# A change to a kernel

A Trainium2 kernel in raw Bass. Each change is traced through the code before it is run; then its result is given, and at the end why.

## The inputs

From the reference program:

~~~python
D_MODEL = 1024
BATCH = 1
SEQ = 1024
DEPTH = 1
DEC_BATCH = 8
DEC_SEQ = 8
PAST_LEN = 2048
PAGE_SIZE = 128
D_ATTN = D_MODEL // 2
D_CONV = D_MODEL - D_ATTN
HEAD_DIM = 64
N_HEADS = D_ATTN // HEAD_DIM
N_KV_HEADS = 2
KV_DIM = N_KV_HEADS * HEAD_DIM
WINDOW = 128
BLOCK = 128
CONV_WIDTH = 31
CONV_GROUPS = 8
MEM_LEN = 256
MEM_HEADS = 4
MEM_HEAD_DIM = D_MODEL // MEM_HEADS
N_GROUPS = 4
EXPERTS_PER_GROUP = 8
N_EXPERTS = N_GROUPS * EXPERTS_PER_GROUP
TOP_K = 2
D_EXPERT = D_MODEL // 4
D_IN = D_ATTN + 2 * KV_DIM + 2 * D_CONV
EPS = 1e-6
NEG_INF = -1e30
kernel_name = 'hymba_swa_conformer_hmoe_step'
~~~

The reference program's inputs, by name, type and shape:

~~~text
x_prompt: float32 [1, 1024, 1024]
x_sample: float32 [8, 8, 1024]
cache_swa_k: float32 [1, 8, 128, 2, 64]
cache_swa_v: float32 [1, 8, 128, 2, 64]
state_conv: float32 [1, 8, 30, 512]
cache_mem_k: float32 [1, 8, 256, 4, 256]
cache_mem_v: float32 [1, 8, 256, 4, 256]
mem_prompt: float32 [1, 256, 1024]
norm_mix_g: float32 [1, 1024]
w_in: float32 [1, 1024, 1792]
q_norm_g: float32 [1, 64]
k_norm_g: float32 [1, 64]
attn_sinks: float32 [1, 8]
conv_dw_w: float32 [1, 31, 512]
conv_dw_b: float32 [1, 512]
conv_ln_g: float32 [1, 512]
conv_ln_b: float32 [1, 512]
w_out: float32 [1, 1024, 1024]
norm_xa_g: float32 [1, 1024]
norm_mem_g: float32 [1, 1024]
w_mq: float32 [1, 1024, 1024]
w_mk: float32 [1, 1024, 1024]
w_mv: float32 [1, 1024, 1024]
mq_norm_g: float32 [1, 256]
mk_norm_g: float32 [1, 256]
w_mo: float32 [1, 1024, 1024]
norm_ffn_g: float32 [1, 1024]
w_router_group: float32 [1, 1024, 4]
b_router_group: float32 [1, 4]
w_router_expert: float32 [1, 1024, 32]
b_router_expert: float32 [1, 32]
w_exp_gate: float32 [1, 32, 1024, 256]
w_exp_up: float32 [1, 32, 1024, 256]
w_exp_down: float32 [1, 32, 256, 1024]
~~~

## The kernel

This version passes the check below. Parts that the changes do not touch are left out, as marked.

~~~python
import numpy as np
import concourse.bass as bass
from concourse import mybir
from contextlib import ExitStack
D = 1024
DC = D // 128
SEQ, DEC_B, DEC_T = 1024, 8, 8
NS = DEC_B * DEC_T
NTOK = SEQ + NS
HEADS, HD, KVH = 8, 64, 2
CONV, TAPS = 512, 31
CC = CONV // 128
PAST = TAPS - 1
DIN = 512 + 2 * 128 + 2 * CONV
MEM, MH, MHD = 256, 4, 256
NG, EPG = 4, 8
NE, FE = 32, 256
NT = 9
OVER = 16
NSLOT = NE + OVER
NB = NE + 1
# ... lines 22 to 27 stand in the diff
CONSTS = [("ident", 128), ("mean", 128), ("dist", 256), ("dist_s", 772), ("tri", 128), ("ones", 128),
          ("iota", 128), ("tri33", 33), ("tok", NT), ("thr", 8), ("o16", OVER)]
CAT = {}
_at = 0
for _n, _w in CONSTS:
    CAT[_n] = (_at, _at + _w)
    _at += _w
NCONST = _at
def shape_constants():
# ... lines 37 to 58 left out
    put("iota", np.tile(p[None, :], (128, 1)))
    put("tri33", (np.arange(32)[:, None] < np.arange(33)[None, :]) * 1.0)
    tok = np.zeros((128, NT))
# ... lines 62 to 65 left out
    put("thr", np.tile(128.0 * np.arange(1, 9)[None, :], (128, 1)))
    put("o16", np.tile(np.arange(OVER)[None, :], (128, 1)))
    return c
def rows_of(s):
    return NS if s == 0 else 128
def build(nc, i, o):
# ... lines 72 to 75 left out
    X = mybir.AxisListType.X
    ctx = ExitStack()
    with ctx:
# ... lines 79 to 82 left out
        W = sb("W", 38912)
        RIN, ROUT, RMQ, RMO = 0, 14336, 22528, 30720
        G = sb("G", 12800)
# ... lines 86 to 94 left out
        LG = sb("LG", NT * 36)
        WR = sb("WR", DC * 36)
        gates = sb("gates", 2 * NT)
        idxs = sb("idxs", 4, i32)
        rows_i = sb("rows_i", PASSES * 2 * NT, i32)
        idx_i = sb("idx_i", NSLOT, i32)
        eid_i = sb("eid_i", OVER + 1, i32)
        mhalf = sb("mhalf", 1)
        st = sb("st", 96)
        def view(base, off, *dims):
            n = int(np.prod(dims))
            v = base[:, off:off + n]
            if len(dims) == 2:
                return v.rearrange("p (a b) -> p a b", a=dims[0])
            if len(dims) == 3:
                return v.rearrange("p (a b c) -> p a b c", a=dims[0], b=dims[1])
            if len(dims) == 4:
                return v.rearrange("p (a b c d) -> p a b c d", a=dims[0], b=dims[1], c=dims[2])
            return v
# ... lines 114 to 121 left out
        XR = [view(G, 4096 + 1024 * r, D) for r in range(4)]
# ... lines 123 to 162 left out
        SQ2 = view(W, ROUT + 5120, D)
        MKB = [view(W, RIN + 2048 * r, 2, D) for r in range(2)]
        MVB = [view(W, RIN + 4096 + 2048 * r, 2, D) for r in range(2)] + MKB
        MKTB = [view(W, RIN + 8192 + 2048 * r, DC, MEM) for r in range(2)]
        QP2 = view(W, RIN + 12288, DEC_B, DC, 32)
# ... lines 168 to 196 stand in the diff
        WD = [view(W, a + 4096, 2, D) for a in SLOT]
        ZG = [view(W, ROUT + 1024 * r, D) for r in range(2)]
        HG = [view(W, ROUT + 2048 + 1024 * r, DC, 128) for r in range(2)]
        YB = [view(W, ROUT + 4096 + 1024 * r, D) for r in range(2)]
        EB = [view(W, ROUT + 6144 + 256 * r, FE) for r in range(2)]
        AB = [view(W, ROUT + 6656 + 256 * r, FE) for r in range(2)]
        AT = [view(W, ROUT + 7168 + 256 * r, 2, 128) for r in range(2)]
        XS = [view(G, a, D) for a in (0, 1024, 2048, 3072, 8192)] + [XR[s % 4] for s in range(5, NT)]
        CY = [view(W, a + 1024 * r, D) for a in (12288, 28672, 36864) for r in range(2)]
        B = [ctx.enter_context(nc.psum_tensor(f"bank{k}", [128, 512], f32)) for k in range(8)]
        x1_d = nc.dram_tensor("x1_scratch", [NTOK, D], f32).ap()
        x2_d = nc.dram_tensor("x2_scratch", [NTOK, D], f32).ap()
# ... lines 209 to 212 left out
        def tok_rows(t, s):
            return t[SEQ:NTOK, :] if s == 0 else t[(s - 1) * 128:s * 128, :]
# ... lines 215 to 220 left out
        M = {n: sem(n) for n in """c_in small_in wmk_in wmv_in win_in wout_in wmq_in wmo_in dist_in wr_in skv_in rconst_in
            moved_out vec_tdone vec_ready mhalf_ready mean_eps
            x_sq x_rs z_ready zt_done ht_ready
            mk_done mv_done mk_sq mk_ssq mk_rs mk_normed mkn_ready mv_ready mkt_done mktA_ready mktD_ready mem_out
            pq_done pub_done qn_ready kn_ready v_ready kvu_out
            ub_sig u_ready qT_done uT_done kT_done qT_ready uT_ready kT_ready
            skt_done skt_ready qp2_zero qp2_ready sst_done sst_ready
            sc_done s_ready nm_ready s_exp p_ready ptA_done ptD_done ptA_ready ptD_ready pvA_done pvD_done otA_ready ot2D_ready
# ... lines 229 to 237 stand in the diff
            "q2_ssq": ("qk_ssq", 2 + 2 * NT),
# ... lines 239 to 261 left out
            "mkbA_ready": ("skt_ready", 2),
# ... lines 263 to 273 stand in the diff
            "over_e": ("gu_exp", NB),
            "over_at": ("at_done", NB),
            "over_atr": ("at_ready", NB),
# ... lines 277 to 282 stand in the diff
        for name, first in ALIAS.items():
# ... lines 284 to 293 left out
        def bc(ap, n, axis):
            if axis == 2:
                return ap[:, :, None].to_broadcast([ap.shape[0], ap.shape[1], n])
            return ap[:, None, :].to_broadcast([ap.shape[0], n, ap.shape[1]])
# ... lines 298 to 308 left out
        def spread_pt(mt, b):
            dst = PTP[:, 2 * mt:2 * mt + 2, b, :].rearrange("p g (h q) -> p g h q", h=MH)[:, :, :, DEC_T * b:DEC_T * b + DEC_T]
# ... lines 311 to 321 left out
        def _(sp):
            kc = i["consts"]
# ... lines 324 to 367 left out
            for it in range(NT + 2):
# ... lines 369 to 405 left out
                if s3 == 6 or s3 == 7:
                    s = s3 - 6
                    sp.wait_ge(x1_out[s], 32)
                    sp.dma_start(XR[s][0:rows_of(s), :], tok_rows(x1_d, s)).then_inc(x1_in[s], 16)
# ... lines 410 to 415 left out
                sp.dma_start(MKB[b % 2], i["cache_mem_k"][0, b].rearrange("(h p) e d -> p h (e d)", p=128)).then_inc(mk_in[b % 2], 16)
# ... lines 417 to 422 stand in the diff
                    if s3 <= 4:
                        sp.wait_ge(x2_out[s3 % 4], 16 * (s3 // 4 + 1))
                    sp.dma_start(tok_rows(z3_d, s3), Z3[0:rows_of(s3), :]).then_inc(M["z3_out"], 16)
                if 2 <= it + 2 < NT:
                    k = (it + 2) % 4
                    if it + 2 == 3:
                        sp.wait_ge(x1_out[3], 32)
                    sp.dma_start(XR[k], tok_rows(x1_d, it + 2)).then_inc(x1_in[k], 16)
# ... lines 431 to 438 left out
                if 0 <= s2 < NT:
                    sp.wait_ge(M["x2_ready"], AFTER["x2_ready"] + 2 * s2 + 2)
                    if s2 <= 4:
                        sp.dma_start(tok_rows(x2_d, s2), XR[s2 % 4][0:rows_of(s2), :]).then_inc(x2_out[s2 % 4], 16)
# ... lines 443 to 446 left out
                if s1 == NT - 1:
                    sp.wait_ge(M["mq_done"], AFTER["mq_done"] + 2 * NT)
# ... lines 449 to 463 stand in the diff
                store_y(n)
                if n + 4 < NE:
                    load_expert(sp, n + 4, n % 4, wexp_in[n % 4])
                elif n + 4 == NE:
                    first = sp.value_load(eid_i[0:1, 0:1], min_val=0, max_val=NE - 1)
                    load_expert(sp, first, 0, wexp_in[0])
            total = sp.value_load(eid_i[0:1, OVER:OVER + 1], min_val=0, max_val=OVER)
# ... lines 471 to 477 left out
            for s in range(NT):
                sp.wait_ge(M["cy_used"], 2 * NT * (PASSES - 1) + 2 * s + 2)
                dst = o["y_s"].rearrange("b t d -> (b t) d") if s == 0 else o["y_p"][0, (s - 1) * 128:s * 128, :]
# ... lines 481 to 486 left out
        def _(pool):
# ... lines 488 to 546 left out
            pool.wait_ge(M["route_ready"], 1)
            pool.wait_ge(M["z3_out"], 16 * NT)
            for n in range(2):
                gather(idx_i[:, n:n + 1], zg_in[n], ZG[n])
            for n in range(NB - 2):
                pool.wait_ge(M["zt4_done"], 2 * n + 2)
                gather(idx_i[:, n + 2:n + 3], zg_in[n % 2], ZG[n % 2])
# ... lines 554 to 560 stand in the diff
            for n in range(NB - 2, NE):
                for q in comb_at(n):
                    gather_y(q)
            pool.wait_ge(zg_in[0], 16 * (NE // 2 + 1))
            pool.wait_ge(M["zt4_done"], 2 * NB)
            total = pool.value_load(eid_i[0:1, OVER:OVER + 1], min_val=0, max_val=OVER)
            with pool.Fori(1, OVER) as n:
                with pool.If(total > n):
                    pool.tensor_copy(idxs[:, 0:1], idx_i[:, bass.ds(n + NE, 1)]).then_inc(M["idx_copied"], 1)
                    pool.wait_ge(M["idx_copied"], n)
                    pool.sem_inc(M["gather_go"], 1)
# ... lines 572 to 578 left out
        def _(pe):
# ... lines 580 to 786 left out
            def turn_memory(b):
                pe.wait_ge(mk_in[b % 2], 16 * (b // 2 + 1))
                for mt in range(2):
                    for half, (got, done) in enumerate((("mkbA_ready", "mkb_tA"), ("mkbD_ready", "mkb_tD"))):
                        if b:
                            pe.wait_ge(M[got], AFTER[got] + 2 * b + mt - 1)
                        bank = B[(4 if mt == 0 else 0) + half]
                        for c in range(4):
# ... lines 795 to 803 stand in the diff
                        pe.wait_ge(M["pt2A_ready"], AFTER["pt2A_ready"] + s1 - 1)
# ... lines 805 to 853 left out
                if 0 <= s2 < NT:
# ... lines 855 to 857 left out
                    for mt in range(2):
# ... lines 859 to 861 left out
                        else:
# ... lines 863 to 868 stand in the diff
# ... lines 869 to 882 left out
                    else:
                        for c in range(DC):
                            for mt in range(2):
# ... lines 886 to 892 stand in the diff
                        for c in range(4):
# ... lines 894 to 899 stand in the diff
# ... lines 900 to 902 left out
                if 0 <= s2 < NT:
                    if s2 == 0:
                        pe.wait_ge(M["wmo_in"], 64)
# ... lines 906 to 928 stand in the diff
# ... lines 929 to 941 left out
            def expert_step(n):
                p = n % 2
                if n + 1 < NB:
                    pe.wait_ge(M["hg_ready"], n * 2 + 4)
                    pe.wait_ge(wexp_in[(n + 1) % 4], ((n + 1) // 4 + 1) * 48)
                    if n:
                        pe.wait_ge(M["ab_ready"], n)
                    gate_up((n + 1) % 4, 1 - p).then_inc(M["gu_done"], 1)
                if n + 2 < NB:
# ... lines 951 to 960 stand in the diff
                for mm in down(n % 4, p):
                    mm.then_inc(M["dn_done"], 1)
            pe.wait_ge(M["route_ready"], 1)
            for mm in turn_rows(0, 0, zg_in[0], 16):
                mm.then_inc(M["zt4_done"], 1)
            pe.wait_ge(M["hg_ready"], 2)
            pe.wait_ge(wexp_in[0], 48)
            gate_up(0, 0).then_inc(M["gu_done"], 1)
# ... lines 969 to 992 left out
        def _(act):
# ... lines 994 to 1018 left out
            for it in range(NT + 2):
# ... lines 1020 to 1094 left out
                if s1 < NT:
                    nxt = s1 + 1
# ... lines 1097 to 1115 left out
            for it in range(NT + 2):
# ... lines 1117 to 1128 left out
                if 0 <= s2 < NT:
# ... lines 1130 to 1143 left out
                    if s2 == 0:
                        act.wait_ge(M["ptp_zero"], 1)
                        for b in range(4):
                            dst, src = spread_pt(0, b)
# ... lines 1148 to 1150 left out
                        dst, src = gather_ot(0)
# ... lines 1152 to 1157 left out
                if s1 < NT:
                    n1 = rows_of(s1)
                    act.wait_ge(M["zt_done"], 2 * (s1 + NT + 3))
                    for half in range(2):
                        act.wait_ge(M["mq_done"], AFTER["mq_done"] + 2 * s1 + half + 1)
                        act.activation(Z[0:n1, 512 * half:512 * half + 512], B[4 + half][0:n1, :], ACT.Square).then_inc(M["q2_sq"], 1)
                if s1 + 1 < NT:
                    nxt = s1 + 1
                    act.wait_ge(x1_in[nxt % 4], 16 * (nxt // 4 + 1))
# ... lines 1167 to 1178 stand in the diff
                act.activation(EB[p], B[2 + p][:, 0:FE], ACT.Silu).then_inc(M["gu_exp"], 1)
                act.wait_ge(M["at_done"], n + 1)
                act.activation(AT[p], B[4 + p][:, 0:256].rearrange("p (c t) -> p c t", c=2), ACT.Copy).then_inc(M["at_ready"], 1)
                if n >= 2:
                    act.wait_ge(y_out[p], (n // 2) * 16)
                act.wait_ge(M["dn_done"], n * 2 + 1)
                act.activation(YB[p][:, 0:512], B[6][:, :], ACT.Copy).then_inc(M["yb_readyA"], 1)
# ... lines 1186 to 1198 left out
        def _(dve):
            steps = [0]
            def link(ins):
                steps[0] += 1
                ins.then_inc(M["dve"], 1)
                dve.wait_ge(M["dve"], steps[0])
# ... lines 1205 to 1244 left out
                dve.tensor_tensor(MK_N, MK_N, bc(GMK, MH, 1), ALU.mult).then_inc(M["mkn_ready"], 1)
                dve.wait_ge(M["mkt_done"], 2 * m + 2)
                dve.tensor_copy(MKT[:, 4:8, m * 128:(m + 1) * 128], B[7][:, :].rearrange("p (c t) -> p c t", c=4)).then_inc(M["mktD_ready"], 1)
# ... lines 1248 to 1265 left out
            for it in range(NT + 2):
# ... lines 1267 to 1395 left out
                if 0 <= s3:
                    xr = XR[(s3 + 2) % 4]
                    for half in range(2):
                        dve.wait_ge(M["wo_done"], 2 * s3 + half + 1)
                        cols = slice(512 * half, 512 * half + 512)
                        dve.tensor_tensor(xr[0:n3, cols], B[half][0:n3, :], xr[0:n3, cols], ALU.add).then_inc(M["x1_ready"], 1)
                if 0 <= s2 < NT:
                    conv_taps(s2, CUTS[6], CC * TAPS)
                    if s2 + 1 < NT:
                        dve.wait_ge(M["conv_tap"], CC * TAPS * (s2 + 1))
                        if s2 == 0:
# ... lines 1407 to 1415 stand in the diff
                    take_hT(s1 + NT + 2, n1, V_XA)
                if 0 <= s2 < NT:
# ... lines 1418 to 1425 left out
                    if s2 == 0:
# ... lines 1427 to 1431 left out
                        for b in range(DEC_B):
                            for mt in range(2):
                                dve.wait_ge(M["mkb_tD"], AFTER["mkb_tD"] + 2 * b + mt + 1)
# ... lines 1435 to 1441 stand in the diff
                        dve.wait_ge(M["z3_out"], 16 * s3)
                        dve.wait_ge(M["z3t_done"], 2 * s3)
                    dve.tensor_scalar(Z3[0:n3, :], XR[s3 % 4][0:n3, :], st[0:n3, 41:42], None, ALU.mult).then_inc(M["z3_ready"], 1)
                if 0 <= s2 < NT:
                    if s2 == 0:
# ... lines 1447 to 1454 left out
                        for b in range(4):
                            dst, src = spread_pt(1, b)
# ... lines 1457 to 1461 left out
                        dst, src = gather_ot(1)
                        dve.tensor_copy(dst, src).then_inc(M["ot2D_ready"], 1)
                    else:
# ... lines 1465 to 1469 left out
                        dve.wait_ge(M["dve"], steps[0])
                        dve.tensor_scalar(st[0:n2, 50:54], st[0:n2, 42:46], -MSCALE, None, ALU.mult).then_inc(M["nm2_ready"], 1)
                        dve.wait_ge(M["s2_exp"], AFTER["s2_exp"] + 4 * s2 + 4)
                        link(dve.reciprocal(st[0:n2, 82:86], st[0:n2, 58:62]))
                        dve.tensor_tensor(S2[0:n2, :, :], S2[0:n2, :, :], bc(st[0:n2, 82:86], MEM, 2), ALU.mult).then_inc(M["p2_ready"], 1)
                        dve.wait_ge(M["pt2D_done"], AFTER["pt2D_done"] + s2 + 1)
# ... lines 1476 to 1491 stand in the diff
                    dve.tensor_tensor(LG[0:n3, 36 * s3:36 * s3 + 36], B[2][0:n3, 0:36], br_bc[0:n3, :], ALU.add).then_inc(M["lg_ready"], 1)
                if s1 < NT:
# ... lines 1494 to 1496 left out
                    dve.tensor_reduce(st[0:n1, 32:36], Z[0:n1, :].rearrange("p (h d) -> p h d", h=MH), X, ALU.add).then_inc(M["q2_ssq"], 1)
                    dve.wait_ge(M["q2_ssq"], AFTER["q2_ssq"] + s1 + 1)
                    if s1 + 1 < NT:
                        norm_z(s1 + NT + 3, rows_of(s1 + 1), XR[(s1 + 1) % 4])
                    dve.wait_ge(M["q2_rs"], AFTER["q2_rs"] + s1 + 1)
                    if s1:
                        dve.wait_ge(M["q2T_done"], AFTER["q2T_done"] + 2 * s1)
# ... lines 1504 to 1605 stand in the diff
                    dve.tensor_tensor(buf[:, 4 * half:4 * half + 4, :], B[half][:, :].rearrange("p (c t) -> p c t", c=4), gain(V_FFN + 4 * half, 4), ALU.mult).then_inc(ready, 1)
            def activate(p, e, a):
                return dve.tensor_tensor(a, B[2 + p][:, FE:2 * FE], e, ALU.mult)
            def combine(q):
# ... lines 1610 to 1613 left out
                if q:
                    dve.wait_ge(M["cy_used"], q)
                dve.scalar_tensor_tensor(XS[s][0:n, :], CY[q % CRING][0:n, :], gm[0:n, at:at + 1], XS[s][0:n, :],
                                         ALU.mult, ALU.add).then_inc(M["cy_used"], 1)
            def expert_step(n):
                p = n % 2
                dve.wait_ge(M["gu_exp"], n + 1)
                if n >= 2:
                    dve.wait_ge(M["at_done"], n - 1)
# ... lines 1623 to 1629 stand in the diff
                    take_rows(None, HG[p], M["zt4_done"], n * 2 + 5, M["hg_ready"])
                if n >= 2:
# ... lines 1632 to 1637 stand in the diff
                expert_step(n)
            total = dve.value_load(eid_i[0:1, OVER:OVER + 1], min_val=0, max_val=OVER)
            with dve.Fori(1, OVER) as n:
                with dve.If(total > n):
                    take_rows(None, HG[0], M["over_t"], n * 2 + (2 * NB - 1), M["over_h"])
                    dve.wait_ge(M["over_e"], AFTER["over_e"] + n)
                    activate(0, EB[0], AB[0]).then_inc(M["ab_ready"], 1)
                    dve.wait_ge(y_out[0], n * 16 + 8 * NE)
# ... lines 1646 to 1657 left out
def kernel(**inputs):
# ... lines 1659 to 1668 left out
    i["consts"] = nc.dram_tensor("in_consts", (128, NCONST), f32, kind="ExternalInput").ap()
# ... lines 1670 to 1674 left out
~~~

## The check

Each version is built for the chip and then run in the instruction-level simulator with its race detector on. The run must end, and the outputs must be finite and agree with the reference within bounds. A version can fail by a data race, a semaphore race, a deadlock, NaN or inf, wrong values, a read of memory that it has not written, or a refusal by the build. The simulator fills memory that was never written with NaN and refuses most reads of bytes that still belong to an earlier tile.

## Change 1, to the kernel above

~~~diff
--- before.py
+++ after.py
@@ -22,6 +22,7 @@
 PASSES, PER_PASS = 4, 8
 CRING = 6
 PAD_TOK, PAD_ROW = 4096.0, 60000.0
+OVER_AT = 5
 EPS = 1e-6
 MASKED = 1e30
 SCALE, MSCALE = HD ** -0.5, MHD ** -0.5
@@ -168,29 +169,33 @@
         S2S = view(W, ROUT, 2, MEM)
         OS = view(W, ROUT + 512, 2, MHD)
         PTP = view(W, ROUT + 3072, 4, 4, 128)
-        SQ3 = view(W, ROUT + 6144, D)
-        RC = G[:, 0:NCONST - CAT["tri"][0]]
+        RC = W[:, ROUT + 7680:ROUT + 7680 + NCONST - CAT["tri"][0]]
         def rc(name):
             lo = CAT[name][0] - CAT["tri"][0]
             return RC[:, lo:lo + CAT[name][1] - CAT[name][0]]
         tri, ones, iota, tri33, tok, thr, o16 = (rc(n) for n in ("tri", "ones", "iota", "tri33", "tok", "thr", "o16"))
-        _r = [512]
+        LG3 = view(LG, 0, NT, 36)
+        _t = [ROUT + 6144]
+        def tt(*dims):
+            v = view(W, _t[0], *dims)
+            _t[0] += int(np.prod(dims))
+            return v
+        down8, T_TOP, T_KEY, T_OG, T_SEL, T_O = tt(8), tt(4), tt(EPG), tt(NG), tt(EPG), tt(2, EPG)
+        RO, RP3, RM, RR, RQ, IDXA = tt(2, NE), tt(2, NE), tt(NE), tt(2, 128), tt(2, NE), tt(NE)
+        assert _t[0] <= ROUT + 7680 and NCONST - CAT["tri"][0] <= 450
+        RA = view(W, ROUT + 8130, NE)
+        _r = [0]
         def rt(*dims):
             v = view(G, _r[0], *dims)
             _r[0] += int(np.prod(dims))
             return v
-        down8, R_M1, R_M2, RT9, R_T9, R_PG, R_E2 = rt(8), rt(NT), rt(NT), rt(NT), rt(NT), rt(NT), rt(NT)
-        R_OG, R_K4, R_EG = rt(NT, NG), rt(NT, NG), rt(NT, NG)
-        R_SEL, R_T8, R_K8, R_O1, R_O2 = (rt(NT, EPG) for _ in range(5))
-        RO, RP3 = rt(2 * NT, NE), rt(2 * NT, NE)
-        RM3, RA3 = rt(NT, NE), rt(NT, NE)
-        RM, RA = RM3.rearrange("p t e -> p (t e)"), RA3.rearrange("p t e -> p (t e)")
-        RTOT, R_CNT, R_GT, ROV, RBASE = rt(NE), rt(1), rt(8), rt(128), rt(33)
+        R_T9, R_PG, R_E2, R_EG = rt(NT), rt(NT), rt(NT), rt(NT, NG)
+        R_CNT, R_GT, ROV, RBASE = rt(1), rt(8), rt(128), rt(33)
         R_RANK, R_EXP, R_BASE, R_FL, R_ROW = (rt(2 * NT) for _ in range(5))
-        RG8, RE3, R_EID = rt(2 * NT, 8), rt(OVER, NE), rt(OVER)
+        RE2, RG8, RE3, R_EID = rt(2 * NT, NE), rt(2 * NT, 8), rt(OVER, NE), rt(OVER)
         R_GE, R_PM = rt(PASSES + 1, 2 * NT), rt(PASSES, 2 * NT)
         assert _r[0] <= 4096
-        RR, RQ = view(G, 9216, 2 * NT, 128), view(G, 11520, 2 * NT, NSLOT)
+        RRO, RQO = view(G, 9216, 2 * NT, 128), view(G, 11520, 2 * NT, OVER)
         gm = dwT[:, 0:PASSES * 2 * NT]
         SLOT = [0, 6144, RMQ, RMO]
         WGU = [view(W, a, DC, 2 * FE) for a in SLOT]
@@ -229,9 +234,9 @@
             conv_tap halo ln1_done xc_ready ln_sq ln_diag ln3_done ln2_done lnr_ready ln_rs v_act ln_sig ct_ready wo_done x1_ready
             mkb_used mvb_used ptp_zero os_ready oT_done
             z3_sq z3_rs z3_ready z3_out z3t_done h3_ready rt_done lg_ready
-            r_arg r_exp ex_chain r_pref route_ready
-            idx_copied gather_go zt4_done hg_ready gu_done gu_exp ab_ready at_done at_ready dn_done yb_readyA yb_readyD
-            comb_ready cy_used xs_in y_done dve""".split()}
+            r_tot r_cnt r_ov r_base r_arg route_ready over_ready
+            idx_copied zt4_done hg_ready gu_done gu_exp ab_ready at_done at_ready dn_done yb_readyA yb_readyD
+            cy_used xs_in y_done dve""".split()}
         AFTER, ALIAS = {}, {}
         for name, (first, count) in {
             "q2_sq": ("qk_sq", 4 + 2 * NT),
@@ -263,11 +268,6 @@
             "mkb_tA": ("skt_done", 2),
             "mkb_tD": ("sst_done", 2),
             "mkbD_ready": ("halo", NT - 1),
-            "r_mask": ("r_arg", 2),
-            "r_ov": ("r_arg", 3),
-            "r_rows": ("r_arg", 4),
-            "r_base": ("r_pref", 1),
-            "r_table": ("r_pref", 2),
             "over_t": ("zt4_done", 2 * NB),
             "over_h": ("hg_ready", 2 * NB),
             "over_gu": ("gu_done", NB),
@@ -277,6 +277,13 @@
             "over_dn": ("dn_done", 2 * NB),
             "over_yA": ("yb_readyA", NB),
             "over_yD": ("yb_readyD", NB),
+            "gather_go": ("mhalf_ready", 1),
+            "r_hot": ("mk_normed", 4),
+            "r_rank": ("mkt_done", 4),
+            "r_rows": ("mkn_ready", 2),
+            "r_acc": ("mktD_ready", 2),
+            "r_table": ("vec_tdone", 1),
+            "r_exp": ("sst_ready", 2),
         }.items():
             AFTER[name] = count
             ALIAS[name] = first
@@ -417,6 +424,7 @@
             for it in range(NT + 2):
                 s1, s2, s3 = it, it - 1, it - 2
                 if it == 0:
+                    sp.dma_start(RC, kc[:, CAT["tri"][0]:NCONST]).then_inc(M["rconst_in"], 16)
                     sp.wait_ge(x1_out[2], 48)
                 if s3 >= 0:
                     sp.wait_ge(M["z3_ready"], s3 + 1)
@@ -449,15 +457,12 @@
                     load_expert(sp, 2, 2, wexp_in[2])
             sp.wait_ge(M["mo_done"], AFTER["mo_done"] + 2 * NT)
             load_expert(sp, 3, 3, wexp_in[3])
-            r0 = CAT["tri"][0]
-            sp.wait_ge(M["x2_ready"], AFTER["x2_ready"] + 2 * NT)
-            sp.dma_start(RC, kc[:, r0:NCONST]).then_inc(M["rconst_in"], 16)
             def store_y(n):
                 sp.wait_ge(M["yb_readyA"], n + 1)
                 sp.wait_ge(M["yb_readyD"], n + 1)
                 g = min(n // PER_PASS, PASSES - 1)
                 sp.dma_start(y_d[g][(n - PER_PASS * g) * 128:(n - PER_PASS * g + 1) * 128, :], YB[n % 2]).then_inc(y_out[n % 2], 16)
-            sp.wait_ge(M["comb_ready"], 1)
+            sp.wait_ge(M["over_ready"], 1)
             for s in range(5):
                 sp.dma_start(XS[s][0:rows_of(s), :], tok_rows(x2_d, s)).then_inc(M["xs_in"], 16)
             for n in range(NB):
@@ -554,7 +559,7 @@
                 for q in comb_at(n):
                     if q % (2 * NT) == 0:
                         g = q // (2 * NT)
-                        pool.wait_ge(M["comb_ready"], 1)
+                        pool.wait_ge(M["over_ready"], 1)
                         for p in range(2):
                             pool.wait_ge(y_out[p], 16 * (PER_PASS // 2) * (g + 1))
                     gather_y(q)
@@ -795,9 +800,22 @@
                             k = 4 * half + c
                             mm = pe.transpose(bank[:, c * 128:(c + 1) * 128], MKB[b % 2][:, mt, k * 128:(k + 1) * 128], ident)
                         mm.then_inc(M[done], 1)
+            def route_rank(s4):
+                n4 = rows_of(s4)
+                pe.wait_ge(M["r_hot"], AFTER["r_hot"] + s4 + 1)
+                mm = pe.matmul(B[3][0:n4, 0:NE], tri[0:n4, 0:n4], RM[0:n4, :], start=True, stop=(s4 == 0))
+                if s4:
+                    mm = pe.matmul(B[3][:, 0:NE], ones, RA, start=False, stop=True)
+                mm.then_inc(M["r_rank"], 1)
+            def route_table(s4):
+                n4 = rows_of(s4)
+                pe.wait_ge(M["r_rows"], AFTER["r_rows"] + s4 + 1)
+                for k in range(2):
+                    mm = pe.matmul(B[3][:, 64:64 + NE], RR[0:n4, k, :], RQ[0:n4, k, :], start=(k == 0), stop=(k == 1))
+                mm.then_inc(M["r_table"], 1)
             pe.wait_ge(M["x1_ready"], 2 * NT)
-            for it in range(NT + 2):
-                s1, s2, s3 = it, it - 1, it - 2
+            for it in range(NT + 3):
+                s1, s2, s3, s4 = it, it - 1, it - 2, it - 3
                 if s1 < NT:
                     n1 = rows_of(s1)
                     if s1 >= 2:
@@ -863,6 +881,8 @@
                             for h in range(MH):
                                 mm = pe.transpose(B[mt][:, h * 128:h * 128 + n2], S2[0:n2, h, mt * 128:(mt + 1) * 128], ident[0:n2, 0:n2])
                         mm.then_inc(M["pt2A_done" if mt == 0 else "pt2D_done"], 1)
+                    if s4 >= 0:
+                        route_rank(s4)
                     pe.wait_ge(M["pt2A_ready"], AFTER["pt2A_ready"] + s2 + 1)
                     pe.wait_ge(M["pt2D_ready"], AFTER["pt2D_ready"] + s2 + 1)
                     if s2 == 0:
@@ -886,7 +906,12 @@
                                 mm = pe.matmul(B[6 + c // 4][:, (c % 4) * 128:(c % 4) * 128 + 128], MV[:, mt, c * 128:(c + 1) * 128], PT2[:, mt, c // 2, :], start=(mt == 0), stop=(mt == 1))
                             if c % 4 == 3:
                                 mm.then_inc(M["pv2A_done" if c == 3 else "pv2D_done"], 1)
-                if 0 <= s3:
+                if s2 >= NT:
+                    pe.wait_ge(M["x2_ready"], AFTER["x2_ready"] + 2 * NT)
+                    route_rank(s4)
+                if s4 >= 0 and s3 != NT - 1:
+                    route_table(s4)
+                if 0 <= s3 < NT:
                     n3 = rows_of(s3)
                     pe.wait_ge(M["z3_ready"], s3 + 1)
                     for half in range(2):
@@ -894,6 +919,8 @@
                             k = 4 * half + c
                             mm = pe.transpose(B[half][:, c * 128:c * 128 + n3], Z3[0:n3, k * 128:(k + 1) * 128], ident[0:n3, 0:n3])
                         mm.then_inc(M["z3t_done"], 1)
+                    if s3 == NT - 1:
+                        route_table(s4)
                     pe.wait_ge(M["h3_ready"], 2 * s3 + 2)
                     pe.wait_ge(M["wr_in"], 32)
                     wr = view(WR, 0, DC, 36)
@@ -906,23 +933,17 @@
                     pe.wait_ge(M["ot2A_ready"], AFTER["ot2A_ready"] + s2 + 1)
                     pe.wait_ge(M["ot2D_ready"], s2 + 1)
                     for half in (1, 0):
+                        if half == 1 and s4 >= 0:
+                            pe.wait_ge(M["r_acc"], AFTER["r_acc"] + s4 + 1)
                         if half == 0 and s3 >= 0:
                             pe.wait_ge(M["lg_ready"], s3 + 1)
                         for c in range(DC):
                             mm = pe.matmul(B[2 + half][0:n2, :], OT2[:, c, 0:n2], w_mo[:, c, 512 * half:512 * half + 512], start=(c == 0), stop=(c == DC - 1))
                         mm.then_inc(M["mo_done"], 1)
-            pe.wait_ge(M["r_mask"], AFTER["r_mask"] + 1)
-            pe.wait_ge(M["lg_ready"], NT)
-            pe.wait_ge(M["rconst_in"], 16)
-            pe.matmul(B[0][:, 0:288], tri, RM, start=True, stop=False)
-            pe.matmul(B[0][:, 0:288], ones, RA, start=False, stop=True)
-            pe.matmul(B[1][0:32, 0:1], RTOT, ones[:, 0:1], start=True, stop=True).then_inc(M["r_pref"], 1)
-            pe.wait_ge(M["r_ov"], AFTER["r_ov"] + 1)
-            pe.matmul(B[1][:, 64:97], ROV[0:32, :], tri33[0:32, :], start=True, stop=True).then_inc(M["r_base"], 1)
-            pe.wait_ge(M["r_rows"], AFTER["r_rows"] + 1)
-            for k in range(2 * NT):
-                mm = pe.matmul(B[2][:, 0:NSLOT], RR[:, k, :], RQ[:, k, :], start=(k == 0), stop=(k == 2 * NT - 1))
-            mm.then_inc(M["r_table"], 1)
+            pe.wait_ge(M["r_tot"], 1)
+            pe.matmul(B[5][0:32, 256:257], RA, ones[:, 0:1], start=True, stop=True).then_inc(M["r_cnt"], 1)
+            pe.wait_ge(M["r_ov"], 1)
+            pe.matmul(B[5][:, 320:353], ROV[0:32, :], tri33[0:32, :], start=True, stop=True).then_inc(M["r_base"], 1)
             def turn_rows(n, u, rows_in, count, banks=(0, 1)):
                 pe.wait_ge(rows_in, count)
                 for half in range(2):
@@ -951,10 +972,17 @@
                     for mm in turn_rows(n, p, zg_in[p], (n // 2 + 2) * 16):
                         mm.then_inc(M["zt4_done"], 1)
                 pe.wait_ge(M["ab_ready"], n + 1)
+                if n == OVER_AT + 1:
+                    pe.wait_ge(M["over_ready"], 1)
                 for c in range(2):
                     mm = pe.transpose(B[4 + p][:, c * 128:(c + 1) * 128], AB[p][:, c * 128:(c + 1) * 128], ident)
                 mm.then_inc(M["at_done"], 1)
                 pe.wait_ge(M["at_ready"], n + 1)
+                if n == OVER_AT:
+                    pe.wait_ge(M["r_rows"], AFTER["r_rows"] + NT + 1)
+                    for k in range(2 * NT):
+                        mm = pe.matmul(B[5 - p][:, 256:256 + OVER], RRO[:, k, :], RQO[:, k, :], start=(k == 0), stop=(k == 2 * NT - 1))
+                    mm.then_inc(M["r_table"], 1)
                 if n:
                     pe.wait_ge(M["yb_readyA"], n)
                     pe.wait_ge(M["yb_readyD"], n)
@@ -1167,12 +1195,11 @@
                     if s3 >= 0:
                         act.wait_ge(M["z3_sq"], s3 + 1)
                     act.wait_ge(M["x_sq"], nxt + NT + 2)
-                    act.activation(SQ3[0:rows_of(nxt), :], XR[nxt % 4][0:rows_of(nxt), :], ACT.Square,
+                    act.activation(SQ2[0:rows_of(nxt), :], XR[nxt % 4][0:rows_of(nxt), :], ACT.Square,
                                    accum_out=st[0:rows_of(nxt), (nxt + NT + 2) % 2:(nxt + NT + 2) % 2 + 1]).then_inc(M["x_sq"], 1)
             act.wait_ge(M["r_arg"], 1)
-            act.activation(R_EG, R_EG, ACT.Exp).then_inc(M["r_exp"], 1)
-            act.wait_ge(M["r_arg"], 2)
-            act.activation(R_E2, R_E2, ACT.Exp).then_inc(M["r_exp"], 1)
+            act.activation(R_EG, LG3[:, :, 0:NG], ACT.Exp).then_inc(M["r_exp"], 1)
+            act.activation(R_E2, LG3[:, :, 4], ACT.Exp).then_inc(M["r_exp"], 1)
             def expert_step(n):
                 p = n % 2
                 act.wait_ge(M["gu_done"], n + 1)
@@ -1407,9 +1434,63 @@
                             dve.memset(UT[1][:, :, 0:PAST], 0.0).then_inc(M["halo"], 1)
                         else:
                             dve.tensor_copy(UT[(s2 + 1) % 2][:, :, 0:PAST], UT[s2 % 2][:, :, 128:128 + PAST]).then_inc(M["halo"], 1)
+            def route_hot(s3):
+                n = rows_of(s3)
+                lg, top, key, sel = LG[0:n, 36 * s3:36 * s3 + 36], T_TOP[0:n, :], T_KEY[0:n, :], T_SEL[0:n, :]
+                og = T_OG[0:n, :]
+                def first_max(oh, x, best, w):
+                    link(dve.tensor_reduce(best, x, X, ALU.max))
+                    link(dve.scalar_tensor_tensor(key[:, 0:w], x, best, down8[0:n, 8 - w:8], ALU.is_equal, ALU.mult))
+                    link(dve.tensor_reduce(top[:, 3:4], key[:, 0:w], X, ALU.max))
+                    link(dve.tensor_scalar(oh, key[:, 0:w], top[:, 3:4], None, ALU.is_equal))
+                if s3 == 0:
+                    dve.wait_ge(M["rconst_in"], 16)
+                    link(dve.memset(RA, 0.0))
+                    link(dve.tensor_scalar(down8, iota[:, 0:8], -1.0, 8.0, ALU.mult, ALU.add))
+                dve.wait_ge(M["lg_ready"], s3 + 1)
+                first_max(og, lg[:, 0:NG], top[:, 0:1], NG)
+                link(dve.tensor_scalar(lg[:, 0:NG], lg[:, 0:NG], top[:, 0:1], None, ALU.subtract))
+                link(dve.tensor_scalar(sel, lg[:, NG:NG + EPG], og[:, 0:1], None, ALU.mult))
+                for g in range(1, NG):
+                    link(dve.scalar_tensor_tensor(sel, lg[:, NG + EPG * g:NG + EPG * g + EPG], og[:, g:g + 1], sel, ALU.mult, ALU.add))
+                first_max(T_O[0:n, 0, :], sel, top[:, 1:2], EPG)
+                link(dve.scalar_tensor_tensor(sel, T_O[0:n, 0, :], -3e38, sel, ALU.mult, ALU.add))
+                first_max(T_O[0:n, 1, :], sel, top[:, 2:3], EPG)
+                for k in range(2):
+                    link(dve.tensor_tensor(RO[0:n, k, :].rearrange("p (g e) -> p g e", g=NG), bc(og, EPG, 2), bc(T_O[0:n, k, :], NG, 1), ALU.mult))
+                dve.tensor_tensor(RM[0:n, :], RO[0:n, 0, :], RO[0:n, 1, :], ALU.add).then_inc(M["r_hot"], 1)
+                dve.tensor_tensor(lg[:, 4:5], top[:, 2:3], top[:, 1:2], ALU.subtract).then_inc(M["dve"], 1)
+                steps[0] += 1
+            def route_rows(s4):
+                n = rows_of(s4)
+                keep = LG[0:n, 36 * s4 + 5:36 * s4 + 9]
+                dve.wait_ge(M["r_rank"], AFTER["r_rank"] + s4 + 1)
+                link(dve.tensor_tensor(RP3[0:n], RO[0:n], bc(B[3][0:n, 0:NE], 2, 1), ALU.mult))
+                link(dve.tensor_reduce(keep[:, 0:2], RP3[0:n], X, ALU.add))
+                for k in range(2):
+                    link(dve.tensor_scalar(RR[0:n, k, :], iota[0:n, :], keep[:, k:k + 1], None, ALU.is_equal))
+                dve.tensor_scalar(RQ[0:n], RO[0:n], tok[0:n, s4:s4 + 1], None, ALU.mult).then_inc(M["r_rows"], 1)
+                a = dve.tensor_tensor(RA[0:n, :], RA[0:n, :], RM[0:n, :], ALU.add)
+                if s4 == NT - 1:
+                    a.then_inc(M["r_tot"], 1)
+                else:
+                    link(a)
+                link(dve.tensor_tensor(RP3[0:n], RO[0:n], bc(iota[0:n, 0:NE], 2, 1), ALU.mult))
+                link(dve.tensor_reduce(keep[:, 2:4], RP3[0:n], X, ALU.add))
+            def route_add(s4):
+                dve.wait_ge(M["r_table"], AFTER["r_table"] + s4 + 1)
+                got = B[3][:, 64:64 + NE]
+                if s4 == 0:
+                    link(dve.tensor_scalar(IDXA, got, PAD_TOK, None, ALU.add))
+                else:
+                    link(dve.tensor_tensor(IDXA, IDXA, got, ALU.add))
+                if s4 == NT - 1:
+                    dve.tensor_copy(idx_i[:, 0:NE], IDXA).then_inc(M["route_ready"], 1)
+                else:
+                    dve.sem_inc(M["r_acc"], 1)
             norm_z(NT + 2, rows_of(0), XR[0])
-            for it in range(NT + 2):
-                s1, s2, s3 = it, it - 1, it - 2
+            for it in range(NT + 3):
+                s1, s2, s3, s4 = it, it - 1, it - 2, it - 3
                 if s1 < NT:
                     n1 = rows_of(s1)
                     dve.wait_ge(M["mq_done"], AFTER["mq_done"] + 2 * s1) if s1 else dve.wait_ge(M["pua_done"], AFTER["pua_done"] + NT)
@@ -1435,7 +1516,7 @@
                                 if b >= 2:
                                     dve.wait_ge(M["mkb_used"], b - 1)
                                 dve.tensor_copy(MKTB[b % 2][:, 4:8, mt * 128:(mt + 1) * 128], B[5 if mt == 0 else 1][:, :].rearrange("p (c t) -> p c t", c=4)).then_inc(M["mkbD_ready"], 1)
-                if 0 <= s3:
+                if 0 <= s3 < NT:
                     n3 = rows_of(s3)
                     dve.wait_ge(M["z3_rs"], s3 + 1)
                     if s3:
@@ -1476,16 +1557,23 @@
                         if s2 >= 2:
                             dve.wait_ge(M["pv2D_done"], AFTER["pv2D_done"] + s2 - 1)
                         dve.tensor_copy(PT2[:, 1, :, 0:n2], B[1][:, :].rearrange("p (h t) -> p h t", h=4)[:, :, 0:n2]).then_inc(M["pt2D_ready"], 1)
+                        if s4 >= 0:
+                            route_rows(s4)
                         dve.wait_ge(M["pv2D_done"], AFTER["pv2D_done"] + s2)
                         dve.wait_ge(M["mo_done"], AFTER["mo_done"] + 2 * s2)
                         dve.tensor_copy(OT2[:, 4:8, 0:n2], B[7][:, :].rearrange("p (c t) -> p c t", c=4)[:, :, 0:n2]).then_inc(M["ot2D_ready"], 1)
-                if 0 <= s3:
+                if s2 >= NT:
+                    route_rows(s4)
+                if 0 <= s3 < NT:
                     for half in range(2):
                         dve.wait_ge(M["z3t_done"], 2 * s3 + half + 1)
                         if s3:
                             dve.wait_ge(M["rt_done"], s3)
                         src = B[half][:, :].rearrange("p (c t) -> p c t", c=4)[:, :, 0:n3]
                         dve.tensor_tensor(H3[:, 4 * half:4 * half + 4, 0:n3], src, gain(V_FFN + 4 * half, 4, n3), ALU.mult).then_inc(M["h3_ready"], 1)
+                if s4 >= 0:
+                    route_add(s4)
+                if 0 <= s3 < NT:
                     dve.wait_ge(M["rt_done"], s3 + 1)
                     if s3 == 0:
                         dve.wait_ge(M["moved_out"], 64)
@@ -1504,102 +1592,87 @@
                     for half in range(2):
                         dve.tensor_tensor(QN2[0:n1, 2 * half:2 * half + 2, :], B[4 + half][0:n1, :].rearrange("p (h d) -> p h d", h=2),
                                           bc(st[0:n1, 36 + 2 * half:38 + 2 * half], MHD, 2), ALU.mult).then_inc(M["q2n_ready"], 1)
+                if 0 <= s3 < NT:
+                    route_hot(s3)
                 if 0 <= s2 < NT:
                     xr = XR[s2 % 4]
                     for k, half in enumerate((1, 0)):
                         dve.wait_ge(M["mo_done"], AFTER["mo_done"] + 2 * s2 + k + 1)
                         cols = slice(512 * half, 512 * half + 512)
                         dve.tensor_tensor(xr[0:n2, cols], B[2 + half][0:n2, :], xr[0:n2, cols], ALU.add).then_inc(M["x2_ready"], 1)
-            dve.wait_ge(M["rconst_in"], 16)
-            dve.wait_ge(M["lg_ready"], NT)
-            lg = view(LG, 0, NT, 36)
-            lgG, lgE = lg[:, :, 0:NG], lg[:, :, NG:36].rearrange("p t (g k) -> p t g k", g=NG)
-            def first_max(oh, key, x, top, n):
-                link(dve.tensor_reduce(top, x, X, ALU.max))
-                link(dve.tensor_tensor(key, x, bc(top, n, 2), ALU.is_equal))
-                link(dve.tensor_tensor(key, key, bc(down8[:, 8 - n:8], NT, 1), ALU.mult))
-                link(dve.tensor_reduce(RT9, key, X, ALU.max))
-                link(dve.tensor_tensor(oh, key, bc(RT9, n, 2), ALU.is_equal))
-            link(dve.tensor_scalar(down8, iota[:, 0:8], -1.0, 8.0, ALU.mult, ALU.add))
-            first_max(R_OG, R_K4, lgG, R_M1, NG)
-            dve.tensor_tensor(R_EG, lgG, bc(R_M1, NG, 2), ALU.subtract).then_inc(M["r_arg"], 1)
-            dve.wait_ge(M["r_exp"], 1)
-            link(dve.tensor_reduce(R_PG, R_EG, X, ALU.add))
-            link(dve.reciprocal(R_PG, R_PG))
-            for g in range(NG):
-                src = bc(R_OG[:, :, g], EPG, 2)
-                if g == 0:
-                    link(dve.tensor_tensor(R_SEL, lgE[:, :, g, :], src, ALU.mult))
-                else:
-                    link(dve.tensor_tensor(R_T8, lgE[:, :, g, :], src, ALU.mult))
-                    link(dve.tensor_tensor(R_SEL, R_SEL, R_T8, ALU.add))
-            first_max(R_O1, R_K8, R_SEL, R_M1, EPG)
-            link(dve.scalar_tensor_tensor(R_SEL, R_O1, -3e38, R_SEL, ALU.mult, ALU.add))
-            first_max(R_O2, R_K8, R_SEL, R_M2, EPG)
-            dve.tensor_tensor(R_E2, R_M2, R_M1, ALU.subtract).then_inc(M["r_arg"], 1)
-            dve.wait_ge(M["r_exp"], 2)
-            link(dve.tensor_scalar(R_T9, R_E2, 1.0, None, ALU.add))
-            link(dve.reciprocal(R_T9, R_T9))
-            link(dve.tensor_tensor(gates[:, 0:NT], R_T9, R_PG, ALU.mult))
-            link(dve.tensor_tensor(gates[:, NT:2 * NT], gates[:, 0:NT], R_E2, ALU.mult))
-            for k, oh in enumerate((R_O1, R_O2)):
-                for g in range(NG):
-                    dst = RO[:, k * NT:(k + 1) * NT, g * EPG:(g + 1) * EPG]
-                    link(dve.tensor_tensor(dst, oh, bc(R_OG[:, :, g], EPG, 2), ALU.mult))
-            for k in range(2):
-                link(dve.memset(RO[64:128, k * NT, :], 0.0))
-            link(dve.tensor_tensor(RM3, RO[:, 0:NT, :], RO[:, NT:2 * NT, :], ALU.add))
-            link(dve.memset(RA3[:, 0, :], 0.0))
-            for s in range(1, NT):
-                link(dve.tensor_tensor(RA3[:, s, :], RA3[:, s - 1, :], RM3[:, s - 1, :], ALU.add))
-            dve.tensor_tensor(RTOT, RA3[:, NT - 1, :], RM3[:, NT - 1, :], ALU.add).then_inc(M["r_mask"], 1)
-            dve.wait_ge(M["r_pref"], 1)
-            link(dve.tensor_copy(R_CNT[0:32, :], B[1][0:32, 0:1]))
-            link(dve.tensor_scalar(R_GT[0:32, :], thr[0:32, :], R_CNT[0:32, :], None, ALU.is_lt))
-            link(dve.tensor_reduce(R_CNT[0:32, :], R_GT[0:32, :], X, ALU.add))
-            dve.tensor_copy(ROV[0:32, :], R_CNT[0:32, 0:1].to_broadcast([32, 128])).then_inc(M["r_ov"], 1)
-            for k in range(2):
-                link(dve.tensor_tensor(RP3[:, k * NT:(k + 1) * NT, :], RO[:, k * NT:(k + 1) * NT, :],
-                                       B[0][:, 0:288].rearrange("p (t e) -> p t e", t=NT), ALU.mult))
-            link(dve.tensor_reduce(R_RANK, RP3, X, ALU.add))
-            link(dve.tensor_tensor(RP3, RO, bc(iota[:, 0:NE], 2 * NT, 1), ALU.mult))
-            link(dve.tensor_reduce(R_EXP, RP3, X, ALU.add))
-            dve.wait_ge(M["r_base"], AFTER["r_base"] + 1)
-            link(dve.tensor_copy(RBASE, B[1][:, 64:97]))
-            link(dve.tensor_tensor(RP3, RO, bc(RBASE[:, 0:NE], 2 * NT, 1), ALU.mult))
-            link(dve.tensor_reduce(R_BASE, RP3, X, ALU.add))
-            link(dve.tensor_tensor(RG8, bc(R_RANK, 8, 2), bc(thr, 2 * NT, 1), ALU.is_ge))
-            link(dve.tensor_reduce(R_FL, RG8, X, ALU.add))
-            link(dve.scalar_tensor_tensor(R_ROW, R_FL, -128.0, R_RANK, ALU.mult, ALU.add))
-            link(dve.tensor_tensor(R_BASE, R_BASE, R_FL, ALU.add))
-            link(dve.tensor_scalar(R_BASE, R_BASE, float(NE - 1), None, ALU.add))
-            link(dve.tensor_tensor(R_BASE, R_BASE, R_EXP, ALU.subtract))
-            link(dve.tensor_scalar(R_FL, R_FL, 1.0, None, ALU.min))
-            link(dve.tensor_tensor(R_BASE, R_BASE, R_FL, ALU.mult))
-            link(dve.tensor_tensor(R_EXP, R_EXP, R_BASE, ALU.add))
-            link(dve.scalar_tensor_tensor(R_RANK, R_EXP, 128.0, R_ROW, ALU.mult, ALU.add))
-            for k in range(2 * NT):
-                dve.tensor_scalar(RR[:, k, :], iota, R_ROW[:, k:k + 1], None, ALU.is_equal)
-                a = dve.tensor_scalar(RQ[:, k, :], iota[:, 0:NSLOT], R_EXP[:, k:k + 1], tok[:, k % NT:k % NT + 1], ALU.is_equal, ALU.mult)
-            a.then_inc(M["r_rows"], 1)
-            link(dve.tensor_tensor(RE3, bc(o16, NE, 2), bc(RBASE[:, 1:33], OVER, 1), ALU.is_ge))
-            link(dve.tensor_reduce(R_EID, RE3, X, ALU.add))
-            link(dve.tensor_scalar(R_EID, R_EID, float(NE - 1), None, ALU.min))
-            link(dve.tensor_copy(eid_i[:, 0:OVER], R_EID))
-            link(dve.tensor_copy(eid_i[:, OVER:OVER + 1], RBASE[:, 32:33]))
-            dve.wait_ge(M["r_table"], AFTER["r_table"] + 1)
-            dve.tensor_scalar(idx_i[:, :], B[2][:, 0:NSLOT], PAD_TOK, None, ALU.add).then_inc(M["route_ready"], 1)
-            link(dve.memset(R_GE[:, 0, :], 1.0))
-            link(dve.memset(R_GE[:, PASSES, :], 0.0))
-            for g in range(1, PASSES):
-                link(dve.tensor_scalar(R_GE[:, g, :], R_RANK, float(PER_PASS * 128 * g), None, ALU.is_ge))
-            link(dve.tensor_tensor(R_PM, R_GE[:, 0:PASSES, :], R_GE[:, 1:PASSES + 1, :], ALU.subtract))
-            link(dve.tensor_tensor(view(gm, 0, PASSES, 2 * NT), R_PM, bc(gates[:, :], PASSES, 1), ALU.mult))
-            link(dve.tensor_scalar(R_RANK, R_RANK, -PAD_ROW, None, ALU.add))
-            link(dve.tensor_tensor(R_PM, R_PM, bc(R_RANK, PASSES, 1), ALU.mult))
-            for g in range(PASSES):
-                a = dve.tensor_scalar(view(rows_i, 0, PASSES, 2 * NT)[:, g, :], R_PM[:, g, :], PAD_ROW - PER_PASS * 128 * g, None, ALU.add)
-            a.then_inc(M["comb_ready"], 1)
+            def route_bases():
+                dve.wait_ge(M["r_cnt"], 1)
+                link(dve.tensor_copy(R_CNT[0:32, :], B[5][0:32, 256:257]))
+                link(dve.tensor_scalar(R_GT[0:32, :], thr[0:32, :], R_CNT[0:32, :], None, ALU.is_lt))
+                link(dve.tensor_reduce(R_CNT[0:32, :], R_GT[0:32, :], X, ALU.add))
+                dve.tensor_copy(ROV[0:32, :], R_CNT[0:32, 0:1].to_broadcast([32, 128])).then_inc(M["r_ov"], 1)
+                dve.wait_ge(M["r_base"], 1)
+                link(dve.tensor_copy(RBASE, B[5][:, 320:353]))
+            def route_gates():
+                dve.wait_ge(M["r_exp"], AFTER["r_exp"] + 2)
+                link(dve.tensor_reduce(R_PG, R_EG, X, ALU.add))
+                link(dve.reciprocal(R_PG, R_PG))
+                link(dve.tensor_scalar(R_T9, R_E2, 1.0, None, ALU.add))
+                link(dve.reciprocal(R_T9, R_T9))
+                link(dve.tensor_tensor(gates[:, 0:NT], R_T9, R_PG, ALU.mult))
+                link(dve.tensor_tensor(gates[:, NT:2 * NT], gates[:, 0:NT], R_E2, ALU.mult))
+            def route_slots():
+                link(dve.tensor_copy(R_RANK.rearrange("p (k t) -> p t k", k=2), LG3[:, :, 5:7]))
+                link(dve.tensor_copy(R_EXP.rearrange("p (k t) -> p t k", k=2), LG3[:, :, 7:9]))
+                link(dve.tensor_tensor(RE2, bc(iota[:, 0:NE], 2 * NT, 1), bc(R_EXP, NE, 2), ALU.is_equal))
+                link(dve.tensor_tensor(RE2, RE2, bc(RBASE[:, 0:NE], 2 * NT, 1), ALU.mult))
+                link(dve.tensor_reduce(R_BASE, RE2, X, ALU.add))
+                link(dve.tensor_tensor(RG8, bc(R_RANK, 8, 2), bc(thr, 2 * NT, 1), ALU.is_ge))
+                link(dve.tensor_reduce(R_FL, RG8, X, ALU.add))
+                link(dve.scalar_tensor_tensor(R_ROW, R_FL, -128.0, R_RANK, ALU.mult, ALU.add))
+                link(dve.tensor_tensor(R_BASE, R_BASE, R_FL, ALU.add))
+                link(dve.tensor_scalar(R_BASE, R_BASE, float(NE - 1), None, ALU.add))
+                link(dve.tensor_tensor(R_BASE, R_BASE, R_EXP, ALU.subtract))
+                link(dve.tensor_scalar(R_FL, R_FL, 1.0, None, ALU.min))
+                link(dve.tensor_tensor(R_BASE, R_BASE, R_FL, ALU.mult))
+                link(dve.tensor_tensor(R_EXP, R_EXP, R_BASE, ALU.add))
+                link(dve.scalar_tensor_tensor(R_RANK, R_EXP, 128.0, R_ROW, ALU.mult, ALU.add))
+                link(dve.tensor_scalar(R_EXP, R_EXP, float(-NE), None, ALU.add))
+            def route_over(k0, k1):
+                for k in range(k0, k1):
+                    dve.tensor_scalar(RRO[:, k, :], iota, R_ROW[:, k:k + 1], None, ALU.is_equal)
+                    a = dve.tensor_scalar(RQO[:, k, :], o16, R_EXP[:, k:k + 1], tok[:, k % NT:k % NT + 1], ALU.is_equal, ALU.mult)
+                if k1 == 2 * NT:
+                    a.then_inc(M["r_rows"], 1)
+            def route_eids():
+                link(dve.tensor_tensor(RE3, bc(o16, NE, 2), bc(RBASE[:, 1:33], OVER, 1), ALU.is_ge))
+                link(dve.tensor_reduce(R_EID, RE3, X, ALU.add))
+                link(dve.tensor_scalar(R_EID, R_EID, float(NE - 1), None, ALU.min))
+                link(dve.tensor_copy(eid_i[:, 0:OVER], R_EID))
+                link(dve.tensor_copy(eid_i[:, OVER:OVER + 1], RBASE[:, 32:33]))
+            def route_passes():
+                link(dve.memset(R_GE[:, 0, :], 1.0))
+                link(dve.memset(R_GE[:, PASSES, :], 0.0))
+                for g in range(1, PASSES):
+                    link(dve.tensor_scalar(R_GE[:, g, :], R_RANK, float(PER_PASS * 128 * g), None, ALU.is_ge))
+                link(dve.tensor_tensor(R_PM, R_GE[:, 0:PASSES, :], R_GE[:, 1:PASSES + 1, :], ALU.subtract))
+                link(dve.tensor_tensor(view(gm, 0, PASSES, 2 * NT), R_PM, bc(gates[:, :], PASSES, 1), ALU.mult))
+                link(dve.tensor_scalar(R_RANK, R_RANK, -PAD_ROW, None, ALU.add))
+                link(dve.tensor_tensor(R_PM, R_PM, bc(R_RANK, PASSES, 1), ALU.mult))
+                for g in range(PASSES):
+                    link(dve.tensor_scalar(view(rows_i, 0, PASSES, 2 * NT)[:, g, :], R_PM[:, g, :], PAD_ROW - PER_PASS * 128 * g, None, ALU.add))
+            def route_rest(n):
+                if n == 0:
+                    route_gates()
+                elif n == 1:
+                    route_slots()
+                elif n == 2:
+                    route_over(0, NT)
+                elif n == 3:
+                    route_over(NT, 2 * NT)
+                elif n == 4:
+                    route_eids()
+                elif n == OVER_AT:
+                    route_passes()
+                    dve.wait_ge(M["r_table"], AFTER["r_table"] + NT + 1)
+                    dve.tensor_scalar(idx_i[:, NE:NSLOT], B[5 - n % 2][:, 256:256 + OVER], PAD_TOK, None, ALU.add).then_inc(M["over_ready"], 1)
+            dve.sem_inc(M["r_arg"], 1)
+            route_bases()
             def take_rows(banks, buf, done, count, ready):
                 for half in range(2):
                     dve.wait_ge(done, count + half)
@@ -1623,7 +1696,7 @@
                 activate(p, EB[p], AB[p]).then_inc(M["ab_ready"], 1)
                 for q in comb_at(n):
                     if q == 0:
-                        dve.wait_ge(M["comb_ready"], 1)
+                        dve.wait_ge(M["over_ready"], 1)
                         dve.wait_ge(M["xs_in"], 80)
                     combine(q)
                 if n + 2 < NB:
@@ -1632,6 +1705,7 @@
                     dve.wait_ge(y_out[p], (n // 2) * 16)
                 dve.wait_ge(M["dn_done"], n * 2 + 2)
                 dve.tensor_copy(YB[p][:, 512:1024], B[7][:, :]).then_inc(M["yb_readyD"], 1)
+                route_rest(n)
             take_rows(None, HG[0], M["zt4_done"], 1, M["hg_ready"])
             take_rows(None, HG[1], M["zt4_done"], 3, M["hg_ready"])
             for n in range(NB):
~~~

### Trace

1. Hunks in order.
- `OVER_AT = 5`.
- Views: `SQ3` goes; `RC` moves from G to W at `ROUT + 7680`; per-tile scratch `tt` sits in W at `ROUT + 6144`, `RA` at `ROUT + 8130`; `rt` shrinks in G; `RRO`, `RQO` appear at G 9216 and 11520.
- Semaphores: new `r_tot r_cnt r_ov r_base over_ready`; `comb_ready`, `r_pref`, `ex_chain` go; new aliases `gather_go`, `r_hot`, `r_rank`, `r_rows`, `r_acc`, `r_table`, `r_exp`.
- SP: constants load at `it == 0`; the wait before the `XS` loads becomes `over_ready`.
- Pool: `comb_ready` becomes `over_ready`.
- PE: `route_rank`, `route_table` on `B[3]`, a loop of `NT + 3`, counts in `B[5]`, the overflow table at `n == OVER_AT` with a hold at step 6.
- ACT: squares into `SQ2`, two Exps after one `r_arg`.
- DVE: routing per tile, then `route_rest(n)` closing each expert step.

2. Space in W. The constants from `tri` on are 128+128+128+33+9+8+16 = 450 columns, so `RC` ends at ROUT+8130, where `RA` starts; it ends at ROUT+8162, below RMQ (ROUT+8192). The `tt` sum is 48 + 64+64+32+256+64+32 = 560, ending at ROUT+6704, below 7680. `PTP` ends at 5120 and `SQ2` at 6144. No overlap within the phase.

3. Does the expert phase overwrite the scratch too early? `EB` (6144 to 6656) and `AB` (6656 to 7168) cover `RO`, `RM`, `RR`, `RQ`, `IDXA`. ACT first writes `EB` after `gu_done`; PE reaches that only after `hg_ready >= 2`, which DVE raises after `route_bases`. DVE's last `route_add` has by then met `r_table`, so PE's reads of `RR` and `RQ` are over. `RC` and `RA` lie beyond `AT`, which ends at 7680. That order holds.

4. Is `B[3]` free when `route_rank` writes it? In trip `it`, `r_hot` for s4 was raised in trip `it - 1` before the x2 adds that read `B[3]`, so `r_hot` alone is not enough. For s2 < NT the rank matmul follows the pt2 transposes of `S2`, whose data DVE normalises after those adds; the PE wait on `p2_ready` stands in a left-out line. For s2 >= NT, `pe.wait_ge(M["x2_ready"], AFTER["x2_ready"] + 2 * NT)` is printed. After the table, `mo` half 1 waits on `r_acc`, raised after `IDXA` has taken the columns. Nothing printed contradicts this order.

5. Routing trips. At it = 3, s4 = 0: rank 0 (64 rows, `stop=True`), `route_rows(0)`, `route_table(0)`, `route_add(0)` initialises `IDXA`, so no unwritten read. At it = 10, s4 = 7, s3 = 8: DVE raises `z3_ready` before `route_rows(7)`; PE does rank 7, the z3 transposes, then table 7; DVE writes H3, then does `route_add(7)`. At it = 11, s4 = 8: rank, table, then `route_ready`. No cycle appears here.

6. Squares. `SQ2` takes the next tile's square; ACT waits for `z3_sq` and the previous `x_sq` first. A later z3 square follows `x2_ready` of the trip before, which DVE raises after `norm_z`, and that consumes the x statistics. The left-out lines hold the exact waits. Whether another line still names `SQ3` cannot be seen.

7. Exp. `dve.sem_inc(M["r_arg"], 1)` is an increment with no engine work, so earlier DVE writes must be complete. The last write to LG column 4 does not wait itself, but `steps` counts it and later `link` waits cover it. The final `keep` writes go through `link`. This closes.

8. Expert phase, SP first. The program is now `sp.wait_ge(M["over_ready"], 1)`, five `XS` loads, then `for n in range(NB):` with `store_y(n)` in its body. `store_y` issues the store that does `.then_inc(y_out[n % 2], 16)`. So no y store, not even for n = 0, is issued before `over_ready` is 1.

9. Who raises `over_ready`? Only the last line of `route_rest` in the branch `n == OVER_AT`: `dve.tensor_scalar(idx_i[:, NE:NSLOT], ...).then_inc(M["over_ready"], 1)`. `route_rest(n)` stands last in DVE's `expert_step(n)`, so DVE must complete steps 0 to 4 and the `YB` copy of step 5.

10. DVE trips. n = 0: p = 0, the `y_out` wait is skipped (`if n >= 2`), `yb_readyD` becomes 1, `route_gates`. n = 1: p = 1, skipped again, `yb_readyD` becomes 2, `route_slots`. n = 2: p = 0, `dve.wait_ge(y_out[p], (n // 2) * 16)` asks `y_out[0] >= 16`. This is met by `store_y(0)`, held in SP behind `over_ready`.

11. Could `y_out[0]` already be 16 from elsewhere? The printed counts start at zero with one store per 16: Pool waits `16 * (PER_PASS // 2) * (g + 1)` = 64 after eight stores over two semaphores, and the overflow loop waits `n * 16 + 8 * NE` = 256 + 16n, where 17 stores to slot 0 give 272 at n = 1. No spare increment fits. `y_out` has no printed alias.

12. Could SP get round its wait? It is in-line before the loop, and nothing else issues `store_y` for n < NB. The old `comb_ready` was raised before DVE's expert steps began, so the former wait there did not depend on them. The new one does.

13. ACT meets the same block: at n = 2, `act.wait_ge(y_out[p], (n // 2) * 16)` before `YB[0]`. PE stops soon after: step 3 needs `yb_readyA >= 3` before its down product. The cycle is SP on `over_ready`, DVE on `y_out[0]`, with `y_out[0]` to be raised by SP. It is independent of timing and data.

14. Remaining places. PE's hold at step 6 and the table in `B[4]` at step 5 are not reached. `gather_go` now rides on `mhalf_ready`, whose first count is 1; whether any left-out line waits on it, with `AFTER` added, is unseen, and its printed increment comes after the stop. `RRO` (9216 to 11520) and `RQO` (to 11808) fit G and miss `XS` at 8192 to 9216. DVE reading `B[5]` is allowed, and each operation has at most one PSUM tensor input.

15. Weighing. The routing pipeline before the experts shows no certain fault in printed lines; a race resting on unseen waits there stays possible. The `over_ready` cycle is certain on every schedule: the first two expert steps should complete, and the third should never write `YB[0]`. The forecast is a hang.

Verdict before the run: it deadlocks (chance of passing: 3 in 100).

### Result

The version deadlocked.

~~~text
DeadlockException: Deadlock detected!
simulate(): machine quiescent with 5 timeline(s) still parked — deadlock:
  Core 0: SP waits for DVE, DVE waits for SP.
  The program has branches, so an instruction said to be still to come may never run.
  Core 0: SP is stuck at I-285 (DMACopy, kernel.py:467): over_ready (Sem201) is 0 and must be >= 1. DVE I-10386 (TensorScalarPtr, kernel.py:1673) would add 1, but comes 75 instructions after I-10281, where DVE is stuck.
  Core 0: DVE is stuck at I-10281 (EventSemaphore, just before kernel.py:1707): y_out0 (Sem245) is 0 and must be >= 16. SP I-292 (DMACopy, kernel.py:464) would add 16, but comes 6 instructions after I-285, where SP is stuck; 17 more instructions would add to it.
  Core 0: ACT is stuck at I-5841 (EventSemaphore, just before kernel.py:1212): y_out0 (Sem245) is 0 and must be >= 16. SP I-292 (DMACopy, kernel.py:464) would add 16, but comes 6 instructions after I-285, where SP is stuck; 17 more instructions would add to it.
  Core 0: PL is stuck at I-833 (RegisterMove, just before kernel.py:541): zt4_done (Sem203) is 10 and must be >= 12. PE I-4209 (Matmult, kernel.py:952) would add 1, but comes 12 instructions after I-4196, where PE is stuck; 57 more instructions would add to it.
  Core 0: PE is stuck at I-4196 (EventSemaphore, just before kernel.py:956): wexp_in0 (Sem239) is 48 and must be >= 96. SP I-293 (DMACopy, kernel.py:313) would add 16, but comes 7 instructions after I-285, where SP is stuck; 26 more instructions would add to it.
~~~

## Trying a fix

Steps 8 to 12 hold: SP waits at I-285 for `over_ready`, while DVE and ACT wait for `y_out0` >= 16, which `store_y(0)` would add. The repair must issue stores 0 to 5 first and keep the `XS` loads behind `over_ready`, since they overwrite routing scratch in G.

~~~diff
--- before.py
+++ after.py
@@ -463,9 +463,10 @@
                 g = min(n // PER_PASS, PASSES - 1)
                 sp.dma_start(y_d[g][(n - PER_PASS * g) * 128:(n - PER_PASS * g + 1) * 128, :], YB[n % 2]).then_inc(y_out[n % 2], 16)
-            sp.wait_ge(M["over_ready"], 1)
-            for s in range(5):
-                sp.dma_start(XS[s][0:rows_of(s), :], tok_rows(x2_d, s)).then_inc(M["xs_in"], 16)
             for n in range(NB):
                 store_y(n)
+                if n == OVER_AT:
+                    sp.wait_ge(M["over_ready"], 1)
+                    for s in range(5):
+                        sp.dma_start(XS[s][0:rows_of(s), :], tok_rows(x2_d, s)).then_inc(M["xs_in"], 16)
                 if n + 4 < NE:
                     load_expert(sp, n + 4, n % 4, wexp_in[n % 4])
~~~

DVE step 5 needs `y_out[1]` >= 32 from stores 1 and 3, and PE step 5 needs expert 6, loaded after store 2. Both now precede the SP wait, and `eid_i` is read only at n = 28. The first `combine` likely follows eight stores. The risk is a fault in the now reached part: the overflow table in `B[4]`, or any unseen wait on `gather_go`, whose count starts at 1. A pass is more likely than not. Chance of passing: 77 in 100.

The patched version passed the check.

The pass, not run on a chip, confirms that the cycle is cured; `over_ready` and the `XS` loads stay ordered. Expert 9's load and stores 6 onward still follow `over_ready`. "must issue stores 0 to 5 first" is too strong: steps up to 5 need stores 0 to 3. "read only at n = 28" is false: SP reads `eid_i[0:1, OVER:OVER + 1]` after the loop. Pool's printed waits put the first `gather_y` after eight stores; that the first `combine` waits for that gather rests on left-out lines.

## Why change 1 failed

The rule is program order on SP: a wait cannot depend on work that stands behind it in the same queue. In the original, `comb_ready` was raised before DVE's first expert step, so the same place for the wait was harmless. The Trainium skill's page on debugging hangs lists an unsatisfiable set of semaphore waits among the causes, so a chip would hang too (not run).

The trace in hindsight. The forecast was right, and steps 8 to 12 decided it. Step 13's "PE stops soon after: step 3 needs `yb_readyA >= 3` before its down product" misplaces the stop. That need exists, but PE halts earlier in its step 3, at `wexp_in[0]` for expert 4: 48 held, (4 // 4 + 1) * 48 = 96 wanted. Steps 8 and 12 follow only the y stores and miss that weight loads are held too.

Steps 4, 6 and 14 leave doubts that rest on left-out lines. That the program was built and ran to the expert phase settles the `SQ3` name in step 6. The patched version's pass clears the `B[3]` order and `gather_go` for the check, not for a chip.

To carry over. When a readiness signal is moved later into a pipelined loop, check every engine that waits for it, before its own loop or inside it: whatever that engine would issue after the wait must not be needed by the work that leads up to raising the signal.
